# Two transformer layers: LRU-retention mixer, grouped-query attention, and squared-ReLU MLPs

A Trainium2 kernel in raw Bass, and a series of changes to it. Each change is traced through the code, then its result is given.

The kernel walks 89 column blocks of weights, each in half steps. The sync queue loads `raw`, the scalar engine cuts `w_hi`, the vector engine forms the remainder `w_lo`, and the tensor engine multiplies both against split activations into `acc` or `bank`. A ring of four weight slots is ordered by the semaphores `hi_ready`, `lo_ready` and `half_used`. In the first three chunks of each MLP the "down" blocks run in pairs, whose leading rows are done with seven products, for which some weights and tokens are summed first; `weights_added`, `tokens_added` and `part_added` order those sums. In each slot, `post` evacuates, transposes and splits the previous block's output for later blocks.

## The inputs

The reference program's inputs, by name, type and shape:

~~~text
x: float32 [1, 256, 2048]
norm_mix_w: float32 [2, 2048]
norm_mlp_w: float32 [2, 2048]
final_norm_w: float32 [2048]
hyb_w_in: float32 [1, 2048, 6144]
ret_norm_w: float32 [1, 1024]
lru_conv_w: float32 [1, 4, 1024]
lru_conv_b: float32 [1, 1024]
lru_w_a: float32 [1, 8, 128, 128]
lru_b_a: float32 [1, 1024]
lru_w_x: float32 [1, 8, 128, 128]
lru_b_x: float32 [1, 1024]
lru_lambda: float32 [1, 1024]
hyb_w_out: float32 [1, 2048, 2048]
attn_w_qkv: float32 [1, 2048, 2560]
attn_sinks: float32 [1, 32]
attn_w_out: float32 [1, 2048, 2048]
mlp_w_up: float32 [2, 2048, 8192]
mlp_w_down: float32 [2, 8192, 2048]
~~~

## The kernel

This version passes the check below. Parts that the changes do not touch are left out, as marked.

~~~python
from contextlib import ExitStack
import numpy as np
import concourse.bass as bass
from concourse import mybir
from concourse.alu_op_type import AluOpType as ALU
ACT = mybir.ActivationFunctionType
F32 = mybir.dt.float32
F32R = mybir.dt.float32r
AX_X = mybir.AxisListType.X
P = 128
QUAD = 32
QUADRANTS = P // QUAD
D_MODEL = 2048
SEQ = 256
TT = SEQ // P
KT = D_MODEL // P
NB = 512
COLS = D_MODEL // NB
FF = 4 * D_MODEL
CHUNKS = FF // D_MODEL
CHUNK = 64
EPS = 1e-6
RET_HEADS = 8
RET_DK = 128
HG = NB // RET_DK
LRU_BLOCKS = 8
LG = LRU_BLOCKS // 2
TAPS = 4
LRU_C = 8.0
GELU_2C = 2.0 * float(np.sqrt(2.0 / np.pi))
HD = 64
GROUP = 8
KV = 4
PAIRS = GROUP // 2
SCALE = HD ** -0.5
MASKED = -1e30
DECAY_W = SEQ + P
UNITS = 4
HALVES = 8
RING = 4
AHEAD = 4
MIX_IN = [("xb", 0), ("gate", 0), ("q", 0), ("k", 0), ("v", 0), ("g", 0),
          ("xb", 1), ("gate", 1), ("q", 1), ("k", 1), ("v", 1), ("g", 1)]
MIX_COL = {"q": 0, "k": 2, "v": 4, "g": 6, "xb": 8, "gate": 10}
RESIDUAL = [("res", j) for j in range(COLS)]
def mlp_blocks(last_kind):
    blocks = []
    for c in range(CHUNKS):
        blocks += [("up", j) for j in range(COLS)]
        blocks += [(last_kind if c == CHUNKS - 1 else "down", j) for j in range(COLS)]
    return blocks
BLOCKS = (MIX_IN + RESIDUAL + mlp_blocks("res")
          + [("kv", 0)] + [("aq", g) for g in range(KV)] + RESIDUAL + mlp_blocks("fin"))
NBLK = len(BLOCKS)
# ... lines 55 to 59 left out
PERIOD = 2 * COLS
NORM_OF = [0] * MIX_OUT0 + [None] * COLS + [1] * 32 + [2] * (1 + KV) + [None] * COLS + [3] * 32
BY_ACT = {"xb", "gate", "q", "k", "v", "g", "kv", "aq", "up"}
TURNED = {"xb", "gate", "q", "k", "g", "kv", "aq", "up", "res"}
DIRECT = {"xb", "kv", "aq"}
BY_QUADRANT = {"up", "res"} | DIRECT
SPLIT = {"g", "up", "res"}
PLAIN = TURNED - SPLIT - DIRECT
FROM_STAGE = {"gate"}
TURN_AT = {"q": 4, "k": 4, "g": 4, "gate": 2}
QUADRANTS_AT = {kind: {1: 4, 2: 6, 3: 6} for kind in BY_QUADRANT}
QUADRANTS_AT["aq"] = {0: 16}
QUADRANTS_EARLY = {1: 6, 2: 10}
QUADRANTS_PAIR = {8: 5, 9: 5, 10: 6}
STATIONARY_STARTS = ({MIX_OUT0, MLP0, QKV0, ATT_OUT0, MLP1}
                     | {m + PERIOD * c + COLS for m in (MLP0, MLP1) for c in range(CHUNKS)})
PAIR_CHUNKS = CHUNKS - 1
PAIRS0 = {m + PERIOD * c + COLS + 2 * n for m in (MLP0, MLP1) for c in range(PAIR_CHUNKS) for n in range(2)}
PAIRS1 = {b + 1 for b in PAIRS0}
FIRST_PAIRS = {m + PERIOD * c + COLS for m in (MLP0, MLP1) for c in range(PAIR_CHUNKS)}
PAIR_STEPS = [("P", 1), ("L", 2), ("P", 5), ("L", 3), ("P", 6), ("P", 2), ("P", 4), ("P", 7), ("P", 3),
              ("L", 4), ("L", 5), ("R", 2), ("R", 3), ("R", 4), ("R", 5), ("R", 6), ("R", 7), (None, 0),
              ("L", 6), ("L", 7)]
PAIR_SPLIT = 18
STEP_OF = {what: k for k, what in enumerate(PAIR_STEPS)}
PAIR_UNITS = [("L", 0), ("R", 0), ("L", 1), ("L", 2), ("R", 1), ("R", 2), ("R", 3), ("L", 3)]
PAIR_FREE = [STEP_OF["P", 4] + 1, STEP_OF["P", 3] + 1, STEP_OF["L", 3] + 1, STEP_OF["L", 5] + 1,
             STEP_OF["R", 3] + 1, STEP_OF["R", 5] + 1, STEP_OF["R", 7] + 1, STEP_OF["L", 7] + 1]
PIECE_OF = {1: (0, 0), 5: (0, 0), 6: (0, 0), 2: (0, 1), 4: (0, 1), 7: (1, 0), 3: (1, 1)}
SUM_AFTER = {STEP_OF["P", 1]: 5, STEP_OF["P", 5]: 6, STEP_OF["L", 3]: 7, STEP_OF["P", 2]: 4}
SUM_COUNT = {5: 1, 6: 2, 7: 3, 4: 4}
LAST_TURNED_AT = STEP_OF["R", 6]
WOVEN = ({MIX_OUT0, QKV0, ATT_OUT0}
         | {m + COLS * n for m in (MLP0, MLP1) for n in range(2 * CHUNKS)}) - PAIRS0
NSTEP = [PAIR_SPLIT if b in PAIRS0 else len(PAIR_STEPS) - PAIR_SPLIT if b in PAIRS1 else HALVES
         for b in range(NBLK)]
STEP0 = [sum(NSTEP[:b]) for b in range(NBLK + 1)]
def ring(b, k):
    return (STEP0[b] + k) % RING
def step_at(b, n):
    while b < NBLK and n >= NSTEP[b]:
        n -= NSTEP[b]
        b += 1
    return b, n
def pair_step(b, k):
    if b in PAIRS0:
        return PAIR_STEPS[k]
    if b in PAIRS1:
        return PAIR_STEPS[PAIR_SPLIT + k]
    return None
def weight_at(b, k):
# ... lines 111 to 120 left out
WOVEN_ORDER = ([(0, k) for k in range(6)] + [(1, 0), (1, 1), (0, 6), (0, 7)]
               + [(1, k) for k in range(2, 8)])
ATT_ORDER = ([(0, k) for k in range(6)] + [(1, k) for k in range(4)] + [(0, 6), (0, 7)]
             + [(1, k) for k in range(4, 8)])
def piece(b, k):
    for first in (b, b - 1):
        if first in WOVEN:
            d, h = (ATT_ORDER if first == ATT_OUT0 else WOVEN_ORDER)[HALVES * (b - first) + k]
            return first + d, h
    return b, k
def late(b):
    if b in (ATT_OUT0, ATT_OUT0 + 1):
        return 4 if b == ATT_OUT0 else 1
    if b + 1 in FIRST_PAIRS:
        return 1
    return 2 if b in WOVEN else 0
LRU_IN_SLOT = {2: 0, 3: 1, 4: 2, 5: 3, 8: 4, 9: 5, 10: 6, 11: 7}
LRU_BEFORE = {2: 4, 4: 6, 5: 8}
CONV_AT = [2, 1, 1, 2]
def lru_steps(b, k):
    return [(LRU_IN_SLOT[b - d], d * HALVES + k) for d in (1, 0) if b - d in LRU_IN_SLOT]
ATT_AT = {"scores": 3, "max": 3, "exp": 4, "turn": 7, "value": 8, "out": 9, "low": 8}
def att_steps(b, k):
    return [(BLOCKS[b - 1 - d][1], d * HALVES + k) for d in (1, 0)
            if QKV0 < b - 1 - d < ATT_OUT0]
def quadrants_at(kind, b):
    if b + 1 in FIRST_PAIRS:
        return QUADRANTS_PAIR
    return QUADRANTS_EARLY if b == ATT_OUT0 else QUADRANTS_AT[kind]
def total(kinds, each):
    out = [0]
    for kind, _ in BLOCKS:
        out.append(out[-1] + (each if kind in kinds else 0))
    return out
INIT_HALVES = 2 * COLS
X_TURN_AT = {2: 2, 4: 3}
ZEROS_GROUPS = 2
PIECED = 4
SUMS_AT = {1: 0, 2: 1, 4: 2, 5: 3}
N_EVAC_ACT = total(BY_ACT, TT)
N_EVAC_DVE = total({"res", "down", "fin"}, TT)
N_TURNED = total(TURNED, 2)
N_MOVED = total(TURNED - DIRECT, 2)
N_SPLIT = total(SPLIT, 2)
def out_at(kind, b):
    return (max(quadrants_at(kind, b)) if kind in BY_QUADRANT else TURN_AT[kind]) + 1 + late(b)
N_SQUARED = total({"up"}, TT)
N_SUMS = total({"res", "fin"}, TT)
SUMMED_FIRST = N_SUMS[NBLK - 1] + TT * COLS
class Slot:
    def __init__(self, b, i=None):
        self.b, self.i = b, i
    def plus(self, start, per):
        return start if self.i is None else self.i * per + start
    def halves(self, n):
        per = STEP0[self.b + PERIOD] - STEP0[self.b] if self.i is not None else 0
        return self.plus(STEP0[self.b] + n, per)
    def pairs(self, per, n, b=None):
        return self.plus(per * sum(p < (self.b if b is None else b) for p in PAIRS0) + n, 2 * per)
    def chunks(self, per, n):
        return self.plus(per * sum(p + 1 < self.b for p in FIRST_PAIRS) + n, per)
    def count(self, table, at, more=0):
        x = self.b + at
        per = table[x + PERIOD] - table[x] if self.i is not None else 0
        return self.plus(table[x] + more, per)
def run_slots(engine, body):
    def line(first, last):
        for b in range(first, last):
            body(Slot(b))
# ... lines 190 to 198 left out
def row_groups(b):
    return [0, 2, 3, 1] if MIX_OUT0 <= b < MIX_OUT0 + COLS else [0, 1, 2, 3]
def rope_table():
    half = RET_DK // 2
    freqs = (np.float32(10000.0) ** (-np.arange(half, dtype=np.float32) / np.float32(half))).astype(np.float32)
    ang = np.arange(SEQ, dtype=np.float32)[:, None] * freqs[None, :]
    return np.concatenate([np.cos(ang), np.sin(ang)], axis=1).astype(np.float32)
def decay_table():
    g = 1.0 - 2.0 ** (-5.0 - np.arange(RET_HEADS))
    l, j = np.arange(SEQ)[:, None], np.arange(SEQ)[None, :]
    sees = (l // CHUNK) <= (j // CHUNK)
    d = np.where(sees[None], g[:, None, None] ** np.abs(j - l)[None], 0.0) * RET_DK ** -0.5
    return np.concatenate([d[:, :P, :], d[:, P:, P:]], axis=2).astype(np.float32)
def build(nc, t):
    ctx = ExitStack()
    with ctx:
        def sb(name, shape, dt=F32):
            return ctx.enter_context(nc.sbuf_tensor(name, shape, dt))
        def sem(name):
            return ctx.enter_context(nc.semaphore(name))
# ... lines 219 to 241 left out
        AREA = 10764
# ... lines 243 to 289 left out
        acc = ctx.enter_context(nc.psum_tensor("acc", [P, 2, TT, NB], F32))
        bank = ctx.enter_context(nc.psum_tensor("bank", [P, 4, NB], F32))
# ... lines 292 to 376 left out
        V_NORM = [0, KT, 2 * KT, 3 * KT]
        V_RET, V_CONV = 4 * KT, 4 * KT + 8
        V_CB, V_BA, V_BX, V_LAM = V_CONV + 32, V_CONV + 40, V_CONV + 48, V_CONV + 56
        def vec(c):
            return vecs[:, c:c + 1]
        def x_part(h, e):
            return acc[:, 1, e, 0:SEQ] if h % 2 else bank[:, h + e, 0:SEQ]
        def next_norm(b):
            return {MIX_OUT0: 1, MLP0: 2, ATT_OUT0: 3, MLP1: 4}[
                max(s for s in (MIX_OUT0, MLP0, ATT_OUT0, MLP1) if s <= b)]
        def stationary(b):
            from_b = (MIX_OUT0 <= b < MLP0 or ATT_OUT0 <= b < MLP1
                      or BLOCKS[b][0] == "down" or (b >= MLP0 and BLOCKS[b][0] in ("res", "fin")))
            return (b_hi, b_lo) if from_b else (a_hi, a_lo)
        def accumulator(b, tt):
            if b in PAIRS1:
                return bank[:, 2 * (b // 2 % 2) + tt, :]
            return acc[:, b % 2, tt, :]
        def target(b):
            kind, j = BLOCKS[b]
            if kind == "up":
                return b_hi, b_lo, COLS * j, None
            if kind == "g":
                return b_hi, b_lo, HG * j, V_RET + HG * j
            return a_hi, a_lo, COLS * j, V_NORM[next_norm(b)] + COLS * j
        block = ctx.enter_context(nc.Block())
        @block.sync
        def _(sp):
            x_dram = t["x"].rearrange("a (t p) d -> p (a t) d", p=P)
            def load_x(c0, c1, signal):
                sp.dma_start(x[:, :, c0:c1], x_dram[:, :, c0:c1]).then_inc(signal, 16)
            def load_first(view):
                def load_piece(i):
                    q, e = divmod(i, 4)
                    signal = raw_loaded[0] if i == 3 else raw_piece[i]
                    sp.dma_start(raw[:, q, e:e + 1], view(q, 0)[:, e:e + 1]).then_inc(signal, 16)
# ... lines 413 to 422 left out
                load_piece(5)
                sp.dma_start(raw[:, 1, 2:4], view(1, 0)[:, 2:4]).then_inc(raw_loaded[1], 16)
                for q in range(2, UNITS):
                    w = view(q, 0)
                    load_x(q * NB, (q + 1) * NB, x_loaded[q])
                    sp.dma_start(raw[:, q, 0:2], w[:, 0:2]).then_inc(raw_first[q], 16)
                    sp.dma_start(raw[:, q, 2:4], w[:, 2:4]).then_inc(raw_loaded[q], 16)
            def load(slot, view):
                b0 = slot.b
                for q in range(UNITS):
                    if b0 in PAIRS0:
                        side, g = PAIR_UNITS[q]
                        d = 0 if side == "L" else 1
                    elif b0 in PAIRS1:
                        side, g = PAIR_UNITS[UNITS + q]
                        d = -1 if side == "L" else 0
                    else:
                        b, k = piece(b0, 2 * q)
                        g, d = row_groups(b)[k // 2], b - b0
                    if b0 in PAIRS1:
                        free = PAIR_FREE[q] - PAIR_SPLIT
                    elif b0 - 1 in PAIRS1:
                        free = PAIR_FREE[UNITS + q] - len(PAIR_STEPS)
                    else:
                        free = 2 * q + 2 - HALVES
                    sp.wait_ge(lo_ready, slot.halves(free))
                    sp.dma_start(raw[:, q], view(g, d)).then_inc(raw_loaded[q], 16)
            def units(w):
                return w.rearrange("(g k p) (c n) -> c g p k n", p=P, k=KT // UNITS, n=NB)
# ... lines 452 to 493 left out
        def _(pool):
# ... lines 495 to 500 left out
            for name, r0, n in (("ret_norm_w", 0, 8), ("lru_conv_w", 8, 32), ("lru_conv_b", 40, 8),
                                ("lru_b_a", 48, 8), ("lru_b_x", 56, 8), ("lru_lambda", 64, 8)):
                src = t[name][0]
                src = src.rearrange("w (k p) -> (w k) p", p=P) if name == "lru_conv_w" else \
                    src.rearrange("(k p) -> k p", p=P)
                pool.dma_start(vec_rows[r0:r0 + n, 1, :], src).then_inc(vecs_loaded, 16)
            pool.dma_start(rope[:, :, :], t["rope"].rearrange("(t p) d -> p t d", p=P)).then_inc(rope_loaded, 16)
            def load_gate_w(half):
                for m, name in enumerate(("lru_w_a", "lru_w_x")):
                    pool.dma_start(gate_w[:, m], t[name][0, half * LG:(half + 1) * LG].rearrange(
                        "n c d -> c n d")).then_inc(gate_w_loaded, 16)
            def load_decay(half):
                pool.dma_start(decay[:, :, :], t["decay"][half * HG:(half + 1) * HG].rearrange(
                    "h p j -> p h j")).then_inc(decay_loaded, 16)
# ... lines 515 to 518 left out
            def link(ins):
                links[0] += 1
                ins.then_inc(pool_chain, 1)
                pool.wait_ge(pool_chain, links[0])
# ... lines 523 to 542 left out
        def _(act):
            def cut_hi(slot, n):
                b, h = step_at(slot.b, n)
                if b >= NBLK:
                    return
                what = pair_step(b, h)
                if what == (None, 0):
                    return
                q, e, loads = weight_at(b, h)
                if slot.i is None and b == 0:
                    act.wait_ge((raw_loaded if e else raw_first)[q], 16)
                elif what is not None and what[0] == "P" and what[1] in SUM_COUNT:
                    act.wait_ge(weights_added, slot.pairs(4, SUM_COUNT[what[1]], b))
                elif e == 0 or what is not None:
                    act.wait_ge(raw_loaded[q], slot.plus(16 * loads, 16 * PERIOD))
                if STEP0[slot.b] + n >= RING:
                    act.wait_ge(half_used, slot.halves(n - RING + 1))
                nc.scalar.activation(w_hi[:, ring(b, h)], raw[:, q, 2 * e:2 * e + 2, :],
                                     ACT.Copy).then_inc(hi_ready, 2 if what == ("R", HALVES - 1) else 1)
            def turned_parts(hi, kt, scale, n_turned, n_banks, by_quadrant=False):
                act.wait_ge(turned, n_turned)
                src = (turn if by_quadrant else bank)[:, n_banks, :].rearrange("p (k s) -> p k s", k=2)
                if scale is None:
                    nc.scalar.activation(hi[:, kt:kt + 2, :], src, ACT.Copy).then_inc(turned_hi, 1)
                else:
                    nc.scalar.activation(hi[:, kt, :], src[:, 0, :], ACT.Copy, scale=vec(scale))
                    nc.scalar.activation(hi[:, kt + 1, :], src[:, 1, :], ACT.Copy,
                                         scale=vec(scale + 1)).then_inc(turned_hi, 1)
            def square_sums(norm, j):
# ... lines 572 to 578 left out
            def root(norm):
                act.wait_ge(ms_ready, norm + 1)
                nc.scalar.activation(rms[:, norm, :], ms[:, norm, :], ACT.Sqrt).then_inc(rms_ready, 1)
            def leave(slot, kind, j):
                b = slot.b - 1
                act.wait_ge(half_used, slot.halves(late(b)))
                if b > 0 and BLOCKS[b - 1][0] in DIRECT:
                    act.wait_ge(turned_out, slot.count(N_TURNED, -1, INIT_HALVES))
                norm = NORM_OF[b]
                act.wait_ge(rinv_ready, norm + 1)
                for tt in range(TT):
                    src = acc[:, b % 2, tt, :]
                    s = rinv[:, norm, tt:tt + 1]
                    if kind == "g":
                        nc.scalar.activation(sig_g[:, tt, :], src, ACT.Sigmoid, scale=s).then_inc(sig_g_done, 1)
                    if kind == "v":
                        ins = nc.scalar.activation(v_tok[:, tt, :], src, ACT.Copy, scale=s)
                    elif kind == "kv":
                        nc.scalar.activation(v_att[:, tt, :], src[:, KV * HD:], ACT.Copy, scale=s)
                        ins = nc.scalar.activation(
                            stage[:, tt, :].rearrange("p (g two d) -> p g two d", g=KV, two=2),
                            src[:, 0:KV * HD].rearrange("p (g d) -> p g d", g=KV).unsqueeze(2)
                            .broadcast_to([P, KV, 2, HD]), ACT.Copy, scale=s)
                    else:
                        ins = nc.scalar.activation(stage[:, tt, :], src, ACT.Relu if kind == "up" else ACT.Copy, scale=s)
                    ins.then_inc(evac_act, 1)
                if kind == "up":
                    for tt in range(TT):
                        act.wait_ge(evac_act, slot.count(N_EVAC_ACT, -1, tt + 1))
                        nc.scalar.activation(stage[:, tt, :], stage[:, tt, :], ACT.Square).then_inc(squared, 1)
            def lru(n, step):
                if step == 5:
# ... lines 611 to 647 left out
                    nc.scalar.activation(den_s[:, tt, :], den_s[:, tt, :], ACT.Exp).then_inc(exp_done, 1)
                for tt in range(TT) if k == ATT_AT["turn"] else ():
                    act.wait_ge(probs_turned, TT * g + tt + 1)
                    nc.scalar.activation(probs_t[:, tt],
                                         bank[:, 2 - 2 * tt:4 - 2 * tt, :].rearrange("p e (q s) -> p (e q) s", q=PAIRS),
                                         ACT.Copy).then_inc(probs_t_ready, 1)
                for tt in range(TT) if k == ATT_AT["out"] else ():
                    act.wait_ge(att_done, TT * g + tt + 1)
                    nc.scalar.activation(b_hi[:, PAIRS * g:PAIRS * (g + 1), tt * P:(tt + 1) * P],
                                         bank[:, 2 - 2 * tt, :].rearrange("p (q s) -> p q s", q=PAIRS),
                                         ACT.Copy).then_inc(att_hi, 1)
            def tokens(slot):
                act.wait_ge(tokens_added, slot.chunks(4, 4))
                nc.scalar.activation(s_hi[:, :, :, :], s_sum[:, :, :, :], ACT.Copy).then_inc(tokens_hi, 1)
            def post(slot, k):
                b = slot.b - 1
                if b < 0:
                    return
                kind, j = BLOCKS[b]
                if b + COLS in FIRST_PAIRS and k == HALVES - 1:
                    tokens(slot)
                if k == late(b) and kind in BY_ACT:
                    leave(slot, kind, j)
                if k == 1 + late(b) and kind in ("res", "fin"):
                    act.wait_ge(evac_dve, slot.count(N_EVAC_DVE, 0))
                    square_sums(next_norm(b), j)
                if kind in SPLIT and k == out_at(kind, b):
                    hi, _, kt, scale = target(b)
                    for m in range(2):
                        turned_parts(hi, kt + 2 * m, None if scale is None else scale + 2 * m,
                                     slot.count(N_MOVED, -1, INIT_HALVES + m + 1), m, kind in BY_QUADRANT)
                if k == 4 and kind == "res" and j == COLS - 1:
                    root(next_norm(b))
# ... lines 681 to 687 left out
            def x_parts(j):
                for m in range(2):
                    turned_parts(a_hi, COLS * j + 2 * m, COLS * j + 2 * m, 2 * j + m + 1, 2 * (j % 2) + m)
# ... lines 691 to 703 left out
            def first_slot(k):
                if k in (1, 3):
                    x_parts(2 + k // 2)
                if k in SUMS_AT:
                    square_sums(0, SUMS_AT[k])
                if k == 6:
                    root(0)
# ... lines 711 to 731 left out
            for tt in range(TT):
# ... lines 733 to 748 left out
                for j in (0, 2):
                    xs = x[:, tt, j * NB:(j + 1) * NB]
                    nc.scalar.activation(xs, xs, ACT.Copy, scale=rinv[:, 4, tt:tt + 1]).then_inc(y_act, 1)
        @block.vector
        def _(dve):
            links = [0]
            def link(ins):
                links[0] += 1
                ins.then_inc(chain, 1)
                dve.wait_ge(chain, links[0])
            def cut_lo(slot, n):
# ... lines 760 to 765 left out
                q, e, _ = weight_at(b, h)
                dve.wait_ge(hi_ready, slot.halves(n + 1))
                nc.vector.tensor_tensor(w_lo[:, ring(b, h)], raw[:, q, 2 * e:2 * e + 2, :],
                                        w_hi[:, ring(b, h)].bitcast(F32),
                                        ALU.subtract).then_inc(lo_ready, 2 if what == ("R", HALVES - 1) else 1)
                if b in PAIRS0 and h in SUM_AFTER:
                    add_weights(slot, b, SUM_AFTER[h])
            def add_weights(slot, b, p):
                b11, b21, b12, b22 = (raw[:, q, 2 * e:2 * e + 2, :] for q in range(2) for e in range(2))
                if p == 5:
                    dve.wait_ge(raw_loaded[1], slot.plus(16 * (b + 1), 16 * PERIOD))
                    ins = nc.vector.tensor_tensor(b11, b12, b11, ALU.subtract)
                if p == 6:
                    ins = nc.vector.tensor_tensor(b11, b22, b11, ALU.subtract)
                if p == 7:
                    ins = nc.vector.tensor_tensor(b12, b22, b12, ALU.subtract)
                if p == 4:
                    ins = nc.vector.tensor_tensor(b21, b21, b11, ALU.subtract)
                ins.then_inc(weights_added, 1)
            def add_part(slot, k):
                left, right = (slice((BLOCKS[slot.b + d][1]) * NB, (BLOCKS[slot.b + d][1] + 1) * NB) for d in (0, 1))
                for p, tt, cols, src in ((1, 0, left, 1), (5, 1, right, 0), (6, 0, right, 1), (7, 1, left, 1)):
                    if k == STEP_OF["P", p] + 1:
                        dve.wait_ge(half_used, slot.halves(k))
                        nc.vector.tensor_tensor(x[:, tt, cols], x[:, tt, cols], accumulator(slot.b, src),
                                                ALU.add).then_inc(part_added, 1)
            def add_tokens(slot):
                a = turn[:, :, :].rearrange("p m (k t s) -> p m t k s", k=2, t=TT)
                (a11, a21), (a12, a22) = ([a[:, m, tt] for tt in range(TT)] for m in range(2))
                s1, s2, s3, s4 = (s_sum[:, n] for n in range(4))
                nc.vector.tensor_tensor(s1, a21, a22, ALU.add).then_inc(tokens_added, 1)
                nc.vector.tensor_tensor(s3, a11, a21, ALU.subtract).then_inc(tokens_added, 1)
                dve.wait_ge(tokens_added, slot.chunks(4, 1))
                nc.vector.tensor_tensor(s2, s1, a11, ALU.subtract).then_inc(tokens_added, 1)
                dve.wait_ge(tokens_added, slot.chunks(4, 3))
                nc.vector.tensor_tensor(s4, a12, s2, ALU.subtract).then_inc(tokens_added, 1)
            def tokens_rest(slot):
                dve.wait_ge(tokens_hi, slot.chunks(1, 1))
                nc.vector.tensor_tensor(s_lo[:, :, :, :], s_sum[:, :, :, :], s_hi[:, :, :, :].bitcast(F32),
                                        ALU.subtract).then_inc(tokens_lo, 1)
            def turned_parts(hi, lo, kt, scale, n_split, n_banks, by_quadrant=False):
                dve.wait_ge(turned_hi, n_split)
                src = (turn if by_quadrant else bank)[:, n_banks, :].rearrange("p (k s) -> p k s", k=2)
                if scale is None:
                    nc.vector.tensor_tensor(lo[:, kt:kt + 2, :], src, hi[:, kt:kt + 2, :].bitcast(F32),
# ... lines 811 to 817 left out
            def mean_square(norm, n_sums):
                dve.wait_ge(summed, n_sums)
                link(nc.vector.tensor_reduce(ms[:, norm, :], sums[:, norm, :, :], AX_X, ALU.add))
                nc.vector.tensor_scalar(ms[:, norm, :], ms[:, norm, :], 1.0 / D_MODEL, EPS,
                                        ALU.mult, ALU.add).then_inc(ms_ready, 1)
            def weigh(j):
                dve.wait_ge(final_loaded, 16)
                for tt in range(TT):
                    dve.wait_ge(summed, N_SUMS[NBLK - COLS + j] + TT * COLS + tt + 1)
                    xs = x[:, tt, j * NB:(j + 1) * NB]
                    nc.vector.tensor_tensor(xs, xs, final_w[:, j * NB:(j + 1) * NB], ALU.mult).then_inc(weighted, 1)
            def inverse(norm):
                dve.wait_ge(rms_ready, norm + 1)
                nc.vector.reciprocal(rinv[:, norm, :], rms[:, norm, :]).then_inc(rinv_ready, 1)
# ... lines 832 to 916 left out
                def scores(tt):
                    return bank[:, 2 - 2 * tt:4 - 2 * tt, :].rearrange("p e (q s) -> p (e q) s", q=PAIRS)
                def low_part(tt):
                    dve.wait_ge(att_hi, TT * g + tt + 1)
                    to = slice(PAIRS * g, PAIRS * (g + 1)), slice(tt * P, (tt + 1) * P)
                    nc.vector.tensor_tensor(b_lo[:, to[0], to[1]],
                                            bank[:, 2 - 2 * tt, :].rearrange("p (q s) -> p q s", q=PAIRS),
                                            b_hi[:, to[0], to[1]].bitcast(F32), ALU.subtract).then_inc(att_lo, 1)
                def mask():
                    nc.vector.memset(scores(0)[0:CHUNK, :, 0:CHUNK], MASKED).then_inc(masked, 1)
# ... lines 927 to 947 left out
                    dve.wait_ge(exp_done, n + 1)
                    link(nc.vector.tensor_tensor(den_i[:, tt, :], den[:, tt, :], den_s[:, tt, :], ALU.add))
                    link(nc.vector.reciprocal(den_i[:, tt, :], den_i[:, tt, :]))
                    nc.vector.tensor_tensor(probs[:, tt], probs[:, tt],
                                            den_i[:, tt, :].unsqueeze(2).broadcast_to([P, GROUP, P]),
                                            ALU.mult).then_inc(probs_ready, 1)
            def turn_quadrants(slot, k, kind, j):
                at = {tick + late(slot.b - 1): n for tick, n in quadrants_at(kind, slot.b - 1).items()}
                if k not in at:
                    return
                if k == min(at):
                    dve.wait_ge(turned_out, slot.count(N_TURNED, -1, INIT_HALVES))
                if k == min(at) and kind == "up":
                    dve.wait_ge(squared, slot.count(N_SQUARED, 0))
                if k == min(at) and kind == "res":
                    dve.wait_ge(evac_dve, slot.count(N_EVAC_DVE, 0))
                if k == min(at) and kind in DIRECT:
                    dve.wait_ge(evac_act, slot.count(N_EVAC_ACT, 0))
                src = x[:, :, j * NB:(j + 1) * NB] if kind == "res" else stage
                src = src.rearrange("p t (k f c) -> p t k f c", k=COLS, f=QUADRANTS)
                if kind in DIRECT:
                    tile = {"xb": xb_t[:, :, TAPS - 1:], "kv": kk_t, "aq": qq_t}[kind]
                    dst = tile.rearrange("p k (t a c) -> p t k a c", t=TT, a=QUADRANTS)
                else:
                    dst = turn.rearrange("p m (k t a c) -> p t (m k) a c", k=2, t=TT, a=QUADRANTS)
                done = sum(n for tick, n in at.items() if tick < k)
                for n in range(done, done + at[k]):
                    a, f = divmod(n, QUADRANTS)
                    ins = nc.vector.transpose(dst[f * QUAD:(f + 1) * QUAD, :, :, a, :],
                                              src[a * QUAD:(a + 1) * QUAD, :, :, f, :])
                if k == max(at):
                    ins.then_inc(turned_out if kind in DIRECT else turned, 2)
            def plain_target(kind, j):
                tile = {"gate": gate_t, "q": q_t, "k": k_t}[kind]
                return lambda m: tile[:, 2 * m:2 * m + 2, :]
            def post(slot, k):
                b = slot.b - 1
                if b < 0:
                    return
                kind, j = BLOCKS[b]
                if k == late(b) and kind in ("res", "down", "fin"):
                    dve.wait_ge(half_used, slot.halves(late(b)))
                    for tt in range(TT):
                        c = BLOCKS[b + (b in PAIRS0) - (b in PAIRS1)][1]
                        xs = x[:, tt, c * NB:(c + 1) * NB]
                        nc.vector.tensor_tensor(xs, xs, accumulator(b, tt), ALU.add).then_inc(evac_dve, 1)
                if k == 1 + late(b):
                    if kind in "qk":
                        dve.wait_ge(rope_loaded, 16)
                        dve.wait_ge(evac_act, slot.count(N_EVAC_ACT, 0))
                        rotate()
                    if kind == "g":
                        for tt in range(TT):
                            dve.wait_ge(evac_act, slot.count(N_EVAC_ACT, -1, tt + 1))
                            link(nc.vector.tensor_tensor(turn[:, tt, :], stage[:, tt, :], sig_g[:, tt, :], ALU.mult))
                            nc.vector.tensor_tensor(turn[:, tt, :], turn[:, tt, :], o_tok[:, tt, :],
                                                    ALU.mult).then_inc(gated, 1)
                    if kind == "kv":
                        dve.wait_ge(evac_act, slot.count(N_EVAC_ACT, 0))
                        nc.vector.memset(v_even[0:CHUNK, 0, :], 0.0)
                        nc.vector.tensor_copy(v_even[CHUNK:P, 0, :], v_att[0:CHUNK, 0, :])
                        nc.vector.tensor_copy(v_even[0:CHUNK, 1, :], v_att[CHUNK:P, 0, :])
                        nc.vector.tensor_copy(v_even[CHUNK:P, 1, :], v_att[0:CHUNK, 1, :]).then_inc(values_ready, 1)
                if kind in BY_QUADRANT:
                    turn_quadrants(slot, k, kind, j)
                if kind in TURNED and k == out_at(kind, b):
                    for m in range(2):
                        if kind in SPLIT:
                            hi, lo, kt, scale = target(b)
                            turned_parts(hi, lo, kt + 2 * m, None if scale is None else scale + 2 * m,
                                         slot.count(N_SPLIT, -1, INIT_HALVES + m + 1), m, kind in BY_QUADRANT)
                        elif kind in PLAIN:
                            dve.wait_ge(turned, slot.count(N_MOVED, -1, INIT_HALVES + m + 1))
                            nc.vector.tensor_copy(plain_target(kind, j)(m),
                                                  bank[:, m, :].rearrange("p (k s) -> p k s", k=2)
                                                  ).then_inc(turned_out, 1)
                if slot.b in PAIRS0:
                    add_part(slot, k)
                if b + COLS in FIRST_PAIRS and k == out_at(kind, b):
                    add_tokens(slot)
                if b + COLS in FIRST_PAIRS and k == HALVES - 1:
                    tokens_rest(slot)
                if k == 3 + late(b) and kind == "fin" and j < COLS - 1:
                    weigh(j)
                if k == 3 and kind == "res" and j == COLS - 1:
                    mean_square(next_norm(b), slot.count(N_SUMS, 0, TT * COLS))
                if k == 5 and kind == "res" and j == COLS - 1:
                    inverse(next_norm(b))
            nc.vector.memset(junk[:, :], 0.0).then_inc(junk_zeroed, 1)
            dve.wait_ge(vecs_turned, 1)
            nc.vector.tensor_copy(vecs[:, 0:KT], bank[:, 3, 0:KT]).then_inc(vecs_ready, 1)
            dve.wait_ge(vecs_ready, 1)
            def x_parts(j):
                for m in range(2):
                    turned_parts(a_hi, a_lo, COLS * j + 2 * m, COLS * j + 2 * m, 2 * j + m + 1, 2 * (j % 2) + m)
# ... lines 1043 to 1090 left out
            for tt in range(TT):
# ... lines 1092 to 1095 left out
                if tt < TT - 1:
                    nc.vector.tensor_tensor(xs, xs, done, ALU.add).then_inc(evac_dve, 1)
                else:
                    left, right = slice(0, NB // 2), slice(NB // 2, NB)
                    nc.vector.tensor_tensor(xs[:, left], xs[:, left], done[:, left], ALU.add).then_inc(evac_dve, 1)
                    link(nc.vector.tensor_tensor(xs[:, right], xs[:, right], done[:, right], ALU.add))
                    dve.wait_ge(tile_done, tt + 2)
                    nc.vector.tensor_tensor(xs[:, right], xs[:, right], bank[:, 0, left], ALU.add).then_inc(evac_dve, 1)
                    dve.wait_ge(ms_ready, 5)
                    dve.wait_ge(summed, SUMMED_FIRST + tt + 1)
# ... lines 1106 to 1113 left out
                nc.vector.tensor_scalar(ys, ys, r, None, ALU.mult).then_inc(y_dve, 1)
                nc.vector.scalar_tensor_tensor(xs, xs, r, final_w[:, last], ALU.mult, ALU.mult).then_inc(y_dve, 1)
        @block.tensor
        def _(pe):
            def products(slot, k):
# ... lines 1119 to 1127 left out
                hi, lo = stationary(b)
                pe.wait_ge(lo_ready, slot.halves(k + 1))
                for e in range(2):
                    kt = 4 * row_groups(b)[h // 2] + 2 * (h % 2) + e
                    wh, wl = w_hi[:, ring(slot.b, k), e, :], w_lo[:, ring(slot.b, k), e, :]
                    first, last = begins and e == 0, h == HALVES - 1 and e == 1
                    for tt in range(TT):
# ... lines 1135 to 1138 left out
                        ins = nc.tensor.matmul(a, xl, wh, start=False, stop=last, skip_group_check=joins)
                ins.then_inc(half_used, 2 if what == ("R", HALVES - 1) else 1)
            def product(slot, k, p):
                b = slot.b
                pe.wait_ge(lo_ready, slot.halves(k + 1))
                if p == 5 and b in FIRST_PAIRS:
                    pe.wait_ge(tokens_lo, slot.chunks(1, 1))
                if p in (3, 6, 7):
                    pe.wait_ge(part_added, slot.pairs(4, {6: 1, 3: 2, 7: 3}[p]))
                a = accumulator(b, 1 if p in (1, 6, 7) else 0)
                if p in (2, 4):
                    a = accumulator(b + 1, p // 2 - 1)
                for e in range(2):
# ... lines 1152 to 1160 left out
                    ins = nc.tensor.matmul(a, xl, wh, start=False, stop=False, skip_group_check=True)
                ins.then_inc(half_used, 1)
            def turn_x(h):
                pe.wait_ge((x_piece if h % 2 == 0 else x_loaded)[h // 2], 16)
# ... lines 1165 to 1174 left out
            def first_products(h):
                for e in range(2):
# ... lines 1177 to 1191 left out
                    if kt == 0:
                        turn_x(1)
                ins.then_inc(half_used, 1)
                if h + 2 < PIECED:
                    turn_x(h + 2)
# ... lines 1197 to 1208 left out
            def last_products(slot):
                b = slot.b
                for tt in range(TT):
                    for k in range(HALVES - RING, HALVES):
                        if tt == 0:
                            pe.wait_ge(lo_ready, slot.halves(k + 1))
                        if tt == TT - 1 and k == HALVES - 1:
                            last_half(b, tt)
# ... lines 1217 to 1226 left out
                    if tt < TT - 1:
                        ins.then_inc(tile_done, 1)
            def turn_block(src, banks, parts=(0, 1)):
                for m in parts:
                    for e in range(2):
# ... lines 1232 to 1237 left out
            def post(slot):
                b = slot.b - 1
                kind, j = BLOCKS[b]
                if kind not in TURNED - BY_QUADRANT:
                    return
                if kind in FROM_STAGE:
                    pe.wait_ge(evac_act, slot.count(N_EVAC_ACT, 0))
                    src = stage
                elif kind in "qk":
                    pe.wait_ge(rotated, {("q", 0): 1, ("k", 0): 2, ("q", 1): 3, ("k", 1): 4}[(kind, j)])
                    src = turn
                else:
                    pe.wait_ge(gated, TT * (j + 1))
                    pe.wait_ge(ret_evac, TT * (j + 1))
                    src = turn
                pe.wait_ge(turned_out, slot.count(N_TURNED, -1, INIT_HALVES))
                turn_block(src, 0)
            def lru_gates(n):
# ... lines 1256 to 1285 left out
            def retention(half, k):
                for what, h in {1: [(ret_score, 0), (ret_score, 1)],
                                2: [(ret_value, 0), (ret_score, 2), (ret_value, 1), (ret_score, 3)],
                                3: [(ret_value, 2), (ret_value, 3)]}.get(k, []):
                    what(half, h)
# ... lines 1291 to 1327 left out
            def attention(g, k):
                for name, what in (("scores", att_scores), ("turn", att_turn), ("value", att_value)):
                    for tt in range(TT) if k == ATT_AT[name] else ():
                        what(g, tt)
            def zeros(n):
                for _ in range(n):
                    ins = nc.tensor.matmul(acc[:, 1, 1, 0:P], junk[:, 0:P], junk[:, 0:P], start=True, stop=True)
                ins.then_inc(zeros_done, 1)
# ... lines 1336 to 1342 left out
            def body(slot):
                b = slot.b
                if b >= 2:
                    if BLOCKS[b - 2][0] in BY_ACT:
                        pe.wait_ge(evac_act, slot.count(N_EVAC_ACT, -1))
                    else:
                        pe.wait_ge(evac_dve, slot.count(N_EVAC_DVE, -1))
                if b in STATIONARY_STARTS:
                    pe.wait_ge(turned_out, slot.count(N_TURNED, -1, INIT_HALVES))
                for k in range(NSTEP[b]):
                    what = pair_step(b, k)
# ... lines 1354 to 1358 left out
                    if b in FIRST_PAIRS and k == LAST_TURNED_AT:
                        pe.wait_ge(turned_out, slot.count(N_TURNED, 0, INIT_HALVES))
                    if what == ("R", 2):
                        pe.wait_ge(part_added, slot.pairs(4, 4))
                    if b == 0 and k >= PIECED:
                        pe.wait_ge(turned_out, k + 1)
# ... lines 1365 to 1370 left out
                    if b in WOVEN and k == HALVES - 2:
                        if BLOCKS[b - 1][0] in BY_ACT:
                            pe.wait_ge(evac_act, slot.count(N_EVAC_ACT, 0))
                        else:
                            pe.wait_ge(evac_dve, slot.count(N_EVAC_DVE, 0))
                    if b - 1 in STATIONARY_STARTS and k == 0:
                        pe.wait_ge(turned_out, slot.count(N_TURNED, -1, INIT_HALVES))
                    if b == 0 and k < PIECED:
                        first_products(k)
# ... lines 1380 to 1406 left out
_INS = ["x", "norm_mix_w", "norm_mlp_w", "final_norm_w", "hyb_w_in", "ret_norm_w", "lru_conv_w", "lru_conv_b",
        "lru_w_a", "lru_b_a", "lru_w_x", "lru_b_x", "lru_lambda", "hyb_w_out", "attn_w_qkv", "attn_sinks",
        "attn_w_out", "mlp_w_up", "mlp_w_down"]
def kernel(**inputs):
# ... lines 1411 to 1416 left out
    for name, a in given.items():
        arrays[f"in_{name}"] = a
        tensors[name] = nc.dram_tensor(f"in_{name}", a.shape, mybir.dt.from_np(a.dtype), kind="ExternalInput").ap()
    tensors["out"] = nc.dram_tensor("out_y", (1, SEQ, D_MODEL), F32, kind="ExternalOutput").ap()
# ... lines 1421 to 1424 left out
~~~

## The check

Each version is built for the chip and then run in the instruction-level simulator with its race detector on. The run must end, and the outputs must be finite and agree with the reference within bounds. A version can fail by a data race (a PSUM bank conflict among them), a semaphore race, a deadlock, NaN or inf, wrong values, a read of memory that it has not written, or a refusal by the build. The simulator fills memory that was never written with NaN and refuses most reads of bytes that still belong to an earlier tile.

## Change 1, to the kernel above

This one passes the check and is taken as given; a later change starts from it.

~~~diff
--- before.py
+++ after.py
@@ -785,8 +785,8 @@
             def add_part(slot, k):
                 left, right = (slice((BLOCKS[slot.b + d][1]) * NB, (BLOCKS[slot.b + d][1] + 1) * NB) for d in (0, 1))
                 for p, tt, cols, src in ((1, 0, left, 1), (5, 1, right, 0), (6, 0, right, 1), (7, 1, left, 1)):
-                    if k == STEP_OF["P", p] + 1:
-                        dve.wait_ge(half_used, slot.halves(k))
+                    if k == STEP_OF["P", p]:
+                        dve.wait_ge(half_used, slot.halves(k + 1))
                         nc.vector.tensor_tensor(x[:, tt, cols], x[:, tt, cols], accumulator(slot.b, src),
                                                 ALU.add).then_inc(part_added, 1)
             def add_tokens(slot):
@@ -957,8 +957,6 @@
                     return
                 if k == min(at):
                     dve.wait_ge(turned_out, slot.count(N_TURNED, -1, INIT_HALVES))
-                if k == min(at) and kind == "up":
-                    dve.wait_ge(squared, slot.count(N_SQUARED, 0))
                 if k == min(at) and kind == "res":
                     dve.wait_ge(evac_dve, slot.count(N_EVAC_DVE, 0))
                 if k == min(at) and kind in DIRECT:
~~~

## Change 2, to the kernel above

~~~diff
--- before.py
+++ after.py
@@ -432,10 +432,10 @@
                 for q in range(UNITS):
                     if b0 in PAIRS0:
                         side, g = PAIR_UNITS[q]
-                        d = 0 if side == "L" else 1
+                        d = 1 if side == "L" else 0
                     elif b0 in PAIRS1:
                         side, g = PAIR_UNITS[UNITS + q]
-                        d = -1 if side == "L" else 0
+                        d = 0 if side == "L" else -1
                     else:
                         b, k = piece(b0, 2 * q)
                         g, d = row_groups(b)[k // 2], b - b0
@@ -552,7 +552,7 @@
                 if slot.i is None and b == 0:
                     act.wait_ge((raw_loaded if e else raw_first)[q], 16)
                 elif what is not None and what[0] == "P" and what[1] in SUM_COUNT:
-                    act.wait_ge(weights_added, slot.pairs(4, SUM_COUNT[what[1]], b))
+                    act.wait_ge(weights_added, slot.pairs(4, SUM_COUNT[what[1]]))
                 elif e == 0 or what is not None:
                     act.wait_ge(raw_loaded[q], slot.plus(16 * loads, 16 * PERIOD))
                 if STEP0[slot.b] + n >= RING:
@@ -783,7 +783,7 @@
                     ins = nc.vector.tensor_tensor(b21, b21, b11, ALU.subtract)
                 ins.then_inc(weights_added, 1)
             def add_part(slot, k):
-                left, right = (slice((BLOCKS[slot.b + d][1]) * NB, (BLOCKS[slot.b + d][1] + 1) * NB) for d in (0, 1))
+                left, right = (slice((BLOCKS[slot.b + d][1]) * NB, (BLOCKS[slot.b + d][1] + 1) * NB) for d in (1, 0))
                 for p, tt, cols, src in ((1, 0, left, 1), (5, 1, right, 0), (6, 0, right, 1), (7, 1, left, 1)):
                     if k == STEP_OF["P", p] + 1:
                         dve.wait_ge(half_used, slot.halves(k))
@@ -988,8 +988,7 @@
                 if k == late(b) and kind in ("res", "down", "fin"):
                     dve.wait_ge(half_used, slot.halves(late(b)))
                     for tt in range(TT):
-                        c = BLOCKS[b + (b in PAIRS0) - (b in PAIRS1)][1]
-                        xs = x[:, tt, c * NB:(c + 1) * NB]
+                        xs = x[:, tt, j * NB:(j + 1) * NB]
                         nc.vector.tensor_tensor(xs, xs, accumulator(b, tt), ALU.add).then_inc(evac_dve, 1)
                 if k == 1 + late(b):
                     if kind in "qk":
~~~

The change exchanges the two column blocks of each pair in `load`, `add_part` and the accumulator addition in `post`, and omits `b` from `cut_hi`'s `weights_added` target. Two things are to be checked: whether that target covers the needed sum of block `b` when an earlier slot cuts ahead, and whether loaded columns, partial sums and accumulators all name the same output columns.

`cut_hi` takes its block from `step_at(slot.b, n)`, and `slot.pairs` now counts the members of `PAIRS0` below `slot.b` instead of below `b`. The counts differ only if a member lies from `slot.b` to `b - 1`. Block 20 has 18 steps and block 21 has two. With `AHEAD = 4`, step 17 of slot 20 reaches n = 21, step 1 of block 22, which is `("L", 2)`. The first cut that needs a sum, `("P", 5)`, is step 2 and falls to slot 21. Below 21 and below 22 the only member is 20, so the target is 4 + 1 = 5 either way. Slots 19 and 27 count 0 and 2, as blocks 20 and 28 do.

`load` now fetches the pair's second block for "L" and its first for "R", in both slots. `add_part` takes `left` from d = 1 and `right` from d = 0. `product` sends products 2 and 4, the left sums, to `accumulator(b + 1, ...)`, and the others to block b's. `post` adds each accumulator to its own `j`: second block left, first block right. All three agree.

Verdict: it passes the check.

Result: the version passed the check.

## Change 3, on top of change 1

~~~diff
--- before.py
+++ after.py
@@ -70,17 +70,17 @@
 QUADRANTS_AT = {kind: {1: 4, 2: 6, 3: 6} for kind in BY_QUADRANT}
 QUADRANTS_AT["aq"] = {0: 16}
 QUADRANTS_EARLY = {1: 6, 2: 10}
-QUADRANTS_PAIR = {8: 5, 9: 5, 10: 6}
+QUADRANTS_PAIR = {6: 4, 7: 4, 8: 4, 9: 4}
 STATIONARY_STARTS = ({MIX_OUT0, MLP0, QKV0, ATT_OUT0, MLP1}
                      | {m + PERIOD * c + COLS for m in (MLP0, MLP1) for c in range(CHUNKS)})
 PAIR_CHUNKS = CHUNKS - 1
 PAIRS0 = {m + PERIOD * c + COLS + 2 * n for m in (MLP0, MLP1) for c in range(PAIR_CHUNKS) for n in range(2)}
 PAIRS1 = {b + 1 for b in PAIRS0}
 FIRST_PAIRS = {m + PERIOD * c + COLS for m in (MLP0, MLP1) for c in range(PAIR_CHUNKS)}
-PAIR_STEPS = [("P", 1), ("L", 2), ("P", 5), ("L", 3), ("P", 6), ("P", 2), ("P", 4), ("P", 7), ("P", 3),
-              ("L", 4), ("L", 5), ("R", 2), ("R", 3), ("R", 4), ("R", 5), ("R", 6), ("R", 7), (None, 0),
+PAIR_STEPS = [("P", 1), ("L", 2), ("P", 5), ("L", 3), ("P", 2), ("P", 6), ("P", 4), ("L", 4), ("P", 7),
+              ("L", 5), ("P", 3), ("R", 2), ("R", 3), ("R", 4), ("R", 5), ("R", 6), ("R", 7), (None, 0),
               ("L", 6), ("L", 7)]
-PAIR_SPLIT = 18
+PAIR_SPLIT = 17
 STEP_OF = {what: k for k, what in enumerate(PAIR_STEPS)}
 PAIR_UNITS = [("L", 0), ("R", 0), ("L", 1), ("L", 2), ("R", 1), ("R", 2), ("R", 3), ("L", 3)]
 PAIR_FREE = [STEP_OF["P", 4] + 1, STEP_OF["P", 3] + 1, STEP_OF["L", 3] + 1, STEP_OF["L", 5] + 1,
@@ -664,7 +664,7 @@
                 if b < 0:
                     return
                 kind, j = BLOCKS[b]
-                if b + COLS in FIRST_PAIRS and k == HALVES - 1:
+                if b - 1 + COLS in FIRST_PAIRS and k == 6:
                     tokens(slot)
                 if k == late(b) and kind in BY_ACT:
                     leave(slot, kind, j)
@@ -780,6 +780,7 @@
                 if p == 7:
                     ins = nc.vector.tensor_tensor(b12, b22, b12, ALU.subtract)
                 if p == 4:
+                    dve.wait_ge(weights_added, slot.pairs(4, SUM_COUNT[6], b))
                     ins = nc.vector.tensor_tensor(b21, b21, b11, ALU.subtract)
                 ins.then_inc(weights_added, 1)
             def add_part(slot, k):
@@ -957,6 +958,8 @@
                     return
                 if k == min(at):
                     dve.wait_ge(turned_out, slot.count(N_TURNED, -1, INIT_HALVES))
+                if k == min(at) and kind == "up":
+                    dve.wait_ge(squared, slot.count(N_SQUARED, 0))
                 if k == min(at) and kind == "res":
                     dve.wait_ge(evac_dve, slot.count(N_EVAC_DVE, 0))
                 if k == min(at) and kind in DIRECT:
@@ -1024,6 +1027,8 @@
                 if b + COLS in FIRST_PAIRS and k == out_at(kind, b):
                     add_tokens(slot)
                 if b + COLS in FIRST_PAIRS and k == HALVES - 1:
+                    dve.wait_ge(tokens_added, slot.chunks(4, 4))
+                if b - 1 + COLS in FIRST_PAIRS and k == 7:
                     tokens_rest(slot)
                 if k == 3 + late(b) and kind == "fin" and j < COLS - 1:
                     weigh(j)
~~~

The change reorders `PAIR_STEPS`, splits pairs at 17, advances the last "up" block's transposes, delays `tokens` and `tokens_rest`, and adds `weights_added`, `squared` and `tokens_added` waits. Two things are to be checked: whether sum 4 reads `b11` only after sum 6 has written it, and whether `turn` outlives `add_tokens`' reads and `s_hi` and `s_lo` are complete before product 5.

Under the new order `SUM_AFTER` places sum 5 after step 0, sum 6 after step 2, sum 7 after step 3 and sum 4 after step 4, `("P", 2)`. `("P", 6)` is step 5, so its cut comes too late to order sum 6 before sum 4. The added wait does it: `slot.pairs(4, SUM_COUNT[6], b)` asks for 2 of the pair's 4 increments. Those are sums 5 and 6, since the vector queue is strict FIFO. Sum 4 reads a finished `b11`. `part_added` now rises at steps 0, 2, 5 and 8, so products 6, 7 and 3, at steps 5, 8 and 10, find their targets 1, 3 and 2 met by earlier steps, and products 4 and 3 are still the last readers of the units that `PAIR_FREE` releases after them.

In the first chunk `add_tokens` runs in slot 17 at step 6, and the vector stream waits at step 7 for all four increments. Block 17's transposes write `turn` from step 1 of slot 18, after those reads. `tokens` runs in slot 18 at step 6 on `tokens_added` 4. `tokens_rest` follows at step 7 on `tokens_hi` 1, and product 5 of block 20 waits for `tokens_lo` 1.

Block 19's transposes take steps 7 to 10 of slot 20 behind the `squared` wait. Their split follows at step 11, and the tensor engine needs it at step 15.

Verdict: it passes the check.

Result: the version passed the check.

## Change 4, on top of change 2

~~~diff
--- before.py
+++ after.py
@@ -552,7 +552,7 @@
                 if slot.i is None and b == 0:
                     act.wait_ge((raw_loaded if e else raw_first)[q], 16)
                 elif what is not None and what[0] == "P" and what[1] in SUM_COUNT:
-                    act.wait_ge(weights_added, slot.pairs(4, SUM_COUNT[what[1]]))
+                    act.wait_ge(weights_added, slot.pairs(4, SUM_COUNT[what[1]], b))
                 elif e == 0 or what is not None:
                     act.wait_ge(raw_loaded[q], slot.plus(16 * loads, 16 * PERIOD))
                 if STEP0[slot.b] + n >= RING:
@@ -657,7 +657,7 @@
                                          bank[:, 2 - 2 * tt, :].rearrange("p (q s) -> p q s", q=PAIRS),
                                          ACT.Copy).then_inc(att_hi, 1)
             def tokens(slot):
-                act.wait_ge(tokens_added, slot.chunks(4, 4))
+                act.wait_ge(tokens_added, slot.chunks(1, 1))
                 nc.scalar.activation(s_hi[:, :, :, :], s_sum[:, :, :, :], ACT.Copy).then_inc(tokens_hi, 1)
             def post(slot, k):
                 b = slot.b - 1
~~~

The change passes `b` again to the `weights_added` target in `cut_hi` and makes `tokens` wait for `slot.chunks(1, 1)` instead of `slot.chunks(4, 4)` on `tokens_added`. Two things are to be checked: whether the wait in `tokens` covers all four writes of `s_sum` in every chunk, and whether the `cut_hi` target covers the needed sum of the pair being cut.

`add_tokens` adds 1 to `tokens_added` for each of s1, s3, s2 and s4, in that order, so a chunk makes four increments. It starts s2 only at count 1 and s4 only at count 3. `tokens` copies `s_sum[:, :, :, :]`, all four sums, into `s_hi` on the scalar engine.

In the first chunk both run in slot 17: `add_tokens` at step 6, `tokens` at step 7. No p in `FIRST_PAIRS` has p + 1 below 17, so `slot.chunks(1, 1)` is 1. That count stands as soon as s1 is written, and s2 is released by the very same count. The copy may therefore start while s2 and s4 are still unwritten, and it reads their bytes. In slot 25 the target is 2 against four increments already made, so the wait orders nothing there; slot 17 comes first.

In `cut_hi` the target counts `PAIRS0` below the block being cut. For `("P", 5)` of block 22 that is 4 + 1 = 5, its own sum 5, so this place holds. The fault is the copy of `s_sum`.

Verdict: it reads memory that it has not written, or goes out of bounds.

Result: the version read memory that it had not written, or went out of bounds.

~~~text
RuntimeError: Attempt to read data for sbuf tensor area (id: 29) accessed memory that's partially uninitialized
~~~

## Change 5, on top of change 3

~~~diff
--- before.py
+++ after.py
@@ -86,8 +86,8 @@
 PAIR_FREE = [STEP_OF["P", 4] + 1, STEP_OF["P", 3] + 1, STEP_OF["L", 3] + 1, STEP_OF["L", 5] + 1,
              STEP_OF["R", 3] + 1, STEP_OF["R", 5] + 1, STEP_OF["R", 7] + 1, STEP_OF["L", 7] + 1]
 PIECE_OF = {1: (0, 0), 5: (0, 0), 6: (0, 0), 2: (0, 1), 4: (0, 1), 7: (1, 0), 3: (1, 1)}
-SUM_AFTER = {STEP_OF["P", 1]: 5, STEP_OF["P", 5]: 6, STEP_OF["L", 3]: 7, STEP_OF["P", 2]: 4}
-SUM_COUNT = {5: 1, 6: 2, 7: 3, 4: 4}
+SUM_AFTER = {STEP_OF["P", 1]: 5, STEP_OF["L", 2]: 7, STEP_OF["P", 5]: 6, STEP_OF["P", 2]: 4}
+SUM_COUNT = {5: 1, 7: 2, 6: 3, 4: 4}
 LAST_TURNED_AT = STEP_OF["R", 6]
 WOVEN = ({MIX_OUT0, QKV0, ATT_OUT0}
          | {m + COLS * n for m in (MLP0, MLP1) for n in range(2 * CHUNKS)}) - PAIRS0
~~~

The change moves weight sum 7 from after step L3 to after step L2, ahead of sum 6, and renumbers `SUM_COUNT` to match. Two things are to be checked: whether every reader of the original `b12` has finished when sum 7 overwrites it, and whether each `weights_added` target, including the one before sum 4, is reached only after the sum it stands for.

The original `b12` is read by sum 5, `b12 - b11`, and by sum 7 itself. Sum 6 reads `b22` and `b11`, and `PIECE_OF` gives the piece (1, 0) to product 7 alone, which wants the new value. Sum 5 follows step 0's cut and sum 7 follows step 1's, on the same vector queue. The Trainium skill's VectorE page reports that one vector operation in between removes a stale same-engine read after write, but is silent on a write after a read; step 1's `cut_lo` stands between the two sums in the in-order queue, so sum 5 has likely read `b12` before sum 7 writes it, though no wait orders the two. The wait on `raw_loaded[1]` in front of sum 5 covers the load for both.

The increments now come as 5, 7, 6, 4, and `SUM_COUNT` gives 1, 2, 3, 4 in that order. The cut for `("P", 5)` waits for 1, `("P", 6)` for 3, `("P", 4)` for 4 and `("P", 7)` for 2. Sum 6 reads sum 5's `b11` after `cut_lo` of `("P", 5)`, whose `hi_ready` comes from a cut that waited for 1. The wait before sum 4 reads `SUM_COUNT[6]`, now 3, so sum 6 is included.

Verdict: it passes the check.

Result: the version passed the check.

## Change 6, on top of change 3

~~~diff
--- before.py
+++ after.py
@@ -77,10 +77,10 @@
 PAIRS0 = {m + PERIOD * c + COLS + 2 * n for m in (MLP0, MLP1) for c in range(PAIR_CHUNKS) for n in range(2)}
 PAIRS1 = {b + 1 for b in PAIRS0}
 FIRST_PAIRS = {m + PERIOD * c + COLS for m in (MLP0, MLP1) for c in range(PAIR_CHUNKS)}
-PAIR_STEPS = [("P", 1), ("L", 2), ("P", 5), ("L", 3), ("P", 2), ("P", 6), ("P", 4), ("L", 4), ("P", 7),
-              ("L", 5), ("P", 3), ("R", 2), ("R", 3), ("R", 4), ("R", 5), ("R", 6), ("R", 7), (None, 0),
+PAIR_STEPS = [("P", 1), ("L", 2), ("P", 5), ("L", 3), ("P", 6), ("P", 2), ("P", 4), ("P", 7), ("P", 3),
+              ("L", 4), ("L", 5), ("R", 2), ("R", 3), ("R", 4), ("R", 5), ("R", 6), ("R", 7), (None, 0),
               ("L", 6), ("L", 7)]
-PAIR_SPLIT = 17
+PAIR_SPLIT = 18
 STEP_OF = {what: k for k, what in enumerate(PAIR_STEPS)}
 PAIR_UNITS = [("L", 0), ("R", 0), ("L", 1), ("L", 2), ("R", 1), ("R", 2), ("R", 3), ("L", 3)]
 PAIR_FREE = [STEP_OF["P", 4] + 1, STEP_OF["P", 3] + 1, STEP_OF["L", 3] + 1, STEP_OF["L", 5] + 1,
@@ -780,7 +780,6 @@
                 if p == 7:
                     ins = nc.vector.tensor_tensor(b12, b22, b12, ALU.subtract)
                 if p == 4:
-                    dve.wait_ge(weights_added, slot.pairs(4, SUM_COUNT[6], b))
                     ins = nc.vector.tensor_tensor(b21, b21, b11, ALU.subtract)
                 ins.then_inc(weights_added, 1)
             def add_part(slot, k):
~~~

The change restores the earlier `PAIR_STEPS` order and the split at 18, and removes the `weights_added` wait before sum 4, keeping the moved transposes and token work. Two things are to be checked: whether another wait orders sum 6's write of `b11` before sum 4 reads it, and whether the moved transposes and `tokens_rest` finish before the products that need them under this order.

With the restored order `("P", 6)` is step 4 and `("P", 2)` is step 5, and sum 4 follows step 5's `cut_lo`. Step 4's `cut_lo` stands earlier in the vector stream and waits for `hi_ready` at `slot.halves(5)`. The increment that reaches it comes from `cut_hi` of `("P", 6)`, which first waited for `weights_added` to count 2. The second increment is sum 6. Sum 4 is therefore ordered behind sum 6's write of `b11` through the scalar engine.

Block 19 has `late` 1, so its 16 transposes take steps 7 to 10 of slot 20, four at each, behind `turned_out` and `squared`. The split comes at step 11, and the tensor engine first waits for it at `LAST_TURNED_AT`, step 15. At step 7 `add_part` waits for product 7, which needs `part_added` 3 from steps 0, 2 and 4, and no transpose.

`tokens` runs in slot 18 at step 6 on four increments, and `tokens_rest` at step 7 on `tokens_hi` 1. Product 5 in slot 20 waits for `tokens_lo` 1, so `s_lo` is complete.

Verdict: it passes the check.

Result: the version passed the check.

## Change 7, on top of change 2

~~~diff
--- before.py
+++ after.py
@@ -552,7 +552,7 @@
                 if slot.i is None and b == 0:
                     act.wait_ge((raw_loaded if e else raw_first)[q], 16)
                 elif what is not None and what[0] == "P" and what[1] in SUM_COUNT:
-                    act.wait_ge(weights_added, slot.pairs(4, SUM_COUNT[what[1]]))
+                    act.wait_ge(weights_added, slot.pairs(4, SUM_COUNT[what[1]], b))
                 elif e == 0 or what is not None:
                     act.wait_ge(raw_loaded[q], slot.plus(16 * loads, 16 * PERIOD))
                 if STEP0[slot.b] + n >= RING:
@@ -787,7 +787,7 @@
                 for p, tt, cols, src in ((1, 0, left, 1), (5, 1, right, 0), (6, 0, right, 1), (7, 1, left, 1)):
                     if k == STEP_OF["P", p] + 1:
                         dve.wait_ge(half_used, slot.halves(k))
-                        nc.vector.tensor_tensor(x[:, tt, cols], x[:, tt, cols], accumulator(slot.b, src),
+                        nc.vector.tensor_tensor(x[:, tt, cols], x[:, tt, cols], acc[:, 0, src, :],
                                                 ALU.add).then_inc(part_added, 1)
             def add_tokens(slot):
                 a = turn[:, :, :].rearrange("p m (k t s) -> p m t k s", k=2, t=TT)
~~~

The change passes `b` again to the `weights_added` target in `cut_hi` and makes `add_part` read `acc[:, 0, src, :]` in place of `accumulator(slot.b, src)`. Two things are to be checked: whether every block in `PAIRS0`, after `MLP0` and after `MLP1`, accumulates in `acc[:, 0]`, and whether the `cut_hi` target covers the needed sum of the pair being cut.

`accumulator` returns `acc[:, b % 2, tt, :]` for a block in `PAIRS0`. `MLP0` is 16, so its pairs start at 20, 22, 28 and so on, all even, and `acc[:, 0]` is right there. `BLOCKS` puts `MLP1` at 57, so those pairs start at 61, 63, 69 and so on, all odd: they accumulate in `acc[:, 1]`.

Slot 61 is the first such slot. Block 60, the last "up" block of its chunk, is even, and `leave` reads it from `acc[:, 0, tt, :]` with Relu at step `late(60)` = 1, after `half_used` reaches `slot.halves(1)`. `add_part` for product 1 also runs at step 1, on the same count, and now reads `acc[:, 0, 1, :]`. Its wait is on the tensor engine, not on the scalar read. A row of 512 fp32 is one bank. The Trainium skill's PSUM page forbids two engines in one bank and quadrant at once, two reads included.

The `cut_hi` target counts `PAIRS0` below the block being cut, so it covers that pair's sum. The operand is also wrong, being block 60's output in place of product 1, but the collision occurs at the read itself.

Verdict: it fails with a data race.

Result: the version failed with a data race.

~~~text
PsumBankConflict: PSUM bank conflict (core 0): DVE READ(acc) and the earlier Activation READ(acc) both use PSUM bank 1, partitions 0-31, and nothing orders them: the earlier instruction is Activation instruction #938 and engine DVE is only synchronized with Activation instructions through #936. Two engines may not access one 2048-byte PSUM bank within the same 32-partition quadrant at the same time, reads included and whether or not their bytes overlap (here partitions 0-127 on Activation and 0-127 on DVE): the bank is one single-ported RAM per partition and the hardware does not arbitrate. On trn2 the NEFF runs to completion and NRT reports TRAINIUM_NC_ERROR_TYPE_PSUM_COLLISION (NRT_EXEC_COMPLETED_WITH_ERR, code 1004), a colliding read can return corrupted data and a colliding Activation or DVE write is mostly dropped; measured for every pairing of a PE write, an Activation read or write and a DVE read or write in one block, clean across quadrants and across banks. Order the two with a semaphore wait, or put them on different banks. (neuron-cc's scheduler fences such pairs, in a pass concourse does not run; Tile serializes the accesses to each PSUM bank.)
[cut]
~~~
